# A change to a kernel

A Trainium2 kernel in raw Bass. Each change is traced through the code before it is run; then its result is given, and at the end why.

## The inputs

From the reference program:

~~~python
D_MODEL = 1024
BATCH = 1
SEQ = 1024
DEPTH = 1
DEC_BATCH = 8
DEC_SEQ = 8
PAST_LEN = 8192
PAGE_SIZE = 128
D_MIX = D_MODEL
W_A = D_MIX // 2
W_B = D_MIX - W_A
H_A = 8
H_B = 8
HD_B = W_B // H_B
D_IN = 2 * W_A + 2 * W_B
D_FF = 4 * D_MODEL
CONV_A_WIDTH = 31
CONV_B_WIDTH = 4
RG_C = 8.0
EPS = 1e-6
kernel_name = "hymba_conformer_rglru_adaln_decoder_step"
_drawn_inputs = setup_inputs
def setup_inputs(seed: int = 0) -> dict:
    key = jax.random.key(seed)
    ks = jax.random.split(key, 40)
    f32 = jnp.float32
    def nrm(k, shape, scale):
        return jax.random.normal(k, shape, f32) * scale
    u = jax.random.uniform(ks[0], (DEPTH, W_B), f32, 0.9, 0.999)
    a_base = u ** (1.0 / RG_C)
    lru_lambda = jnp.log(a_base) - jnp.log1p(-a_base)
    return {
        "x_prompt": nrm(ks[1], (BATCH, SEQ, D_MODEL), 1.0),
        "x_sample": nrm(ks[2], (DEC_BATCH, DEC_SEQ, D_MODEL), 1.0),
        "c_prompt": nrm(ks[3], (BATCH, D_MODEL), 1.0),
        "c_sample": nrm(ks[4], (DEC_BATCH, D_MODEL), 1.0),
        "state_conv_a": nrm(ks[5], (DEPTH, DEC_BATCH, CONV_A_WIDTH - 1, W_A), 1.0),
        "state_conv_b": nrm(ks[6], (DEPTH, DEC_BATCH, CONV_B_WIDTH - 1, W_B), 1.0),
        "state_lru_h": nrm(ks[7], (DEPTH, DEC_BATCH, W_B), 0.5),
        "w_ada": nrm(ks[8], (DEPTH, D_MODEL, 6 * D_MODEL), D_MODEL ** -0.5),
        "b_ada": nrm(ks[9], (DEPTH, 6 * D_MODEL), 0.02),
        "g_mix": 1.0 + nrm(ks[10], (DEPTH, D_MODEL), 0.02),
        "w_in": nrm(ks[11], (DEPTH, D_MODEL, D_IN), D_MODEL ** -0.5),
        "b_in": nrm(ks[12], (DEPTH, D_IN), 0.02),
        "conv_a_w": nrm(ks[13], (DEPTH, CONV_A_WIDTH, W_A), CONV_A_WIDTH ** -0.5),
        "conv_a_b": nrm(ks[14], (DEPTH, W_A), 0.02),
        "ln_a_g": 1.0 + nrm(ks[15], (DEPTH, W_A), 0.02),
        "ln_a_b": nrm(ks[16], (DEPTH, W_A), 0.02),
        "conv_b_w": nrm(ks[17], (DEPTH, CONV_B_WIDTH, W_B), CONV_B_WIDTH ** -0.5),
        "conv_b_b": nrm(ks[18], (DEPTH, W_B), 0.02),
        "w_gate_a": nrm(ks[19], (DEPTH, H_B, HD_B, HD_B), HD_B ** -0.5),
        "b_gate_a": nrm(ks[20], (DEPTH, W_B), 0.02),
        "w_gate_x": nrm(ks[21], (DEPTH, H_B, HD_B, HD_B), HD_B ** -0.5),
        "b_gate_x": nrm(ks[22], (DEPTH, W_B), 0.02),
        "lru_lambda": lru_lambda,
        "w_out": nrm(ks[23], (DEPTH, D_MIX, D_MODEL), D_MIX ** -0.5),
        "g_ffn": 1.0 + nrm(ks[24], (DEPTH, D_MODEL), 0.02),
        "w_up": nrm(ks[25], (DEPTH, D_MODEL, D_FF), D_MODEL ** -0.5),
        "w_down": nrm(ks[26], (DEPTH, D_FF, D_MODEL), D_FF ** -0.5),
        "g_final": 1.0 + nrm(ks[27], (D_MODEL,), 0.02),
    }
def setup_inputs(seed=0):
    import zlib
    import numpy as np
    out = dict(_drawn_inputs(seed))
    spreads = {}
    factors = {'g_mix': 2.956,
     'conv_a_b': 8.0,
     'ln_a_g': 22.406,
     'ln_a_b': 23.601,
     'b_gate_a': 8.0,
     'b_gate_x': 8.0,
     'g_ffn': 3.649,
     'g_final': 9.787}
    for name, (base, spread) in spreads.items():
        noise = np.random.default_rng([zlib.crc32(name.encode()), seed]).standard_normal(out[name].shape)
        drawn = base * np.exp(spread * noise) if base else spread * noise
        out[name] = __import__('jax').numpy.asarray(drawn.astype(out[name].dtype))
    for name, factor in factors.items():
        out[name] = (out[name] * factor).astype(out[name].dtype)
    return out
~~~

## The kernel

This version passes the check below. Parts that the changes do not touch are left out, as marked.

~~~python
from contextlib import ExitStack
import concourse.bass as bass
from concourse import mybir
F32 = mybir.dt.float32
F32R = mybir.dt.float32r
ALU = mybir.AluOpType
ACT = mybir.ActivationFunctionType
AX = mybir.AxisListType
P = 128
D = 1024
KD = D // P
SEQ = 1024
NB, TB = 8, 8
SMP = NB * TB
TOK = SEQ + SMP
NT = SEQ // P + 1
WA = 512
J = WA // P
KA, KB = 31, 4
FF = 4096
FI = 4
NBLK = FF // (FI * P)
CH = 384
# ... lines 24 to 29 stand in the diff
RB_P = KB - 1 + SEQ
RB_S = KB - 1 + TB
RB_W = RB_P + NB * RB_S
STEPS_A = KA + 1
EPS = 1e-6
# ... lines 35 to 39 left out
GW = 512
# ... lines 41 to 43 left out
ADA_S = 4
# ... lines 45 to 47 left out
W_OUT0 = 16
W_MLP0 = W_OUT0 + KD
def trunk(nc, x_prompt, x_sample, c_prompt, c_sample, state_conv_a, state_conv_b, state_lru_h,
# ... lines 51 to 54 left out
    with ctx:
        def sb(name, shape, dt=F32):
            return ctx.enter_context(nc.sbuf_tensor(name, shape, dt))
# ... lines 58 to 70 left out
        ident = sb("ident", [P, P])
        mean_w = sb("mean_w", [P, P])
        par = sb("par", [P, N_PAR])
        caw = sb("caw", [P, KA * J])
        mod = sb("mod", [P, 48, 9])
        sc_m = sb("sc_m", [P, KD, 9])
        sc_f = sb("sc_f", [P, KD, 9])
        pick = sb("pick", [P, 9])
        c_sig_t = sb("c_sig_t", [P, KD, 9])
        c_t = sb("c_t", [P, KD, 9])
        h_end = sb("h_end", [P, J, 9])
        h0 = sb("h0", [P, NB, J])
        hb = sb("hb", [P, 2, J])
        k4 = sb("k4", [P, 2, J])
        sp = sb("sp", [P, 5, J])
# ... lines 86 to 91 stand in the diff
        rr = shared([("tail_a", [P, J, NB * (KA - 1)], F32)],
                    [("gt_tok", [P, 2, KD, SMP], F32)])
        tail_a, gt_tok = rr["tail_a"], rr["gt_tok"]
        rs = shared([("h_st", [9, WA], F32)], [("ada_late", [P, 4, KD, P], F32)],
                    [("w_hi", [P, 2, D], F32R), ("w_lo", [P, 2, D], F32R)])
        h_st, ada_late, w_hi, w_lo = (rs[n] for n in ("h_st", "ada_late", "w_hi", "w_lo"))
        stk = sb("stk", [P, KD, P], F32R)
        rx = shared([("conv_a_below", [P, J, TOK], F32), ("smp_prod", [P, 2, SMP, KA], F32)],
                    [("conv_a", [P, J, TOK], F32), ("gel", [P, J, TOK], F32)],
                    [("x2", [P, NT, D], F32)])
        conv_a, smp_prod, gel, x2 = rx["conv_a"], rx["smp_prod"], rx["gel"], rx["x2"]
        rh = shared([("ada0", [P, ADA0, KD, GW], F32)],
                    [("tmp_a", [P, KD, TOK], F32), ("tmp_b", [P, KD, TOK], F32)],
                    [("act_hi", [P, KD, TOK], F32R), ("act_lo", [P, KD, TOK], F32R)])
        ada0, act_hi, act_lo = rh["ada0"], rh["act_hi"], rh["act_lo"]
        tmp_a, tmp_b = rh["tmp_a"], rh["tmp_b"]
        rw = shared([("ld_sa", [120, 2, WA], F32), ("ld_c", [9, 2, D], F32),
                     ("ld_par", [P, 3, P], F32), ("ld_sb", [NB * (KB - 1), WA], F32)],
                    [("lru", [P, J, TOK], F32), ("ga", [P, J, GA_W], F32), ("rec", [P, J, RB_W], F32),
# ... lines 111 to 116 left out
        lru, ga, rec, sg, wb_hi, wb_lo = (rw[n] for n in ("lru", "ga", "rec", "sg", "wb_hi", "wb_lo"))
        tail_p = rw["tail_p"]
        cb = ga[:, :, 0:TOK]
# ... lines 120 to 127 left out
        sq, relu, relu2, stage, xn = rt["sq"], rt["relu"], rt["relu2"], rt["stage"], rt["xn"]
        ps = ctx.enter_context(nc.psum_tensor("ps", [P, 8, 512], F32))
# ... lines 130 to 132 left out
        raw_in = [sem("raw_in0"), sem("raw_in1")]
# ... lines 134 to 136 left out
        late_used, late_mod = sem("late_used"), sem("late_mod")
        staged_out = sem("staged_out")
# ... lines 139 to 153 left out
        hi_ready, lo_ready = sem("hi_ready"), sem("lo_ready")
# ... lines 155 to 158 left out
        gated, tails = sem("gated"), sem("tails")
        st_tr, st_cp = sem("st_tr"), sem("st_cp")
        gate_a, gate_x = sem("gate_a"), sem("gate_x")
        a_done, th_done, q_done, m_done, h_done, yb_done = (
            sem(n) for n in ("a_done", "th_done", "q_done", "m_done", "h_done", "yb_done"))
        k_done = sem("k_done")
        mean_done, xc_done, sq_done, var_done, sd_done, xs_done, sig_done, ya_done = (
            sem(n) for n in ("mean_done", "xc_done", "sq_done", "var_done", "sd_done", "xs_done",
                             "sig_done", "ya_done"))
        yhi_done, ylo_done = sem("yhi_done"), sem("ylo_done")
        yah_done, yal_done, a2_done, hend_done = (sem(n) for n in ("yah_done", "yal_done", "a2_done", "hend_done"))
        gt_mm, gt_cp = sem("gt_mm"), sem("gt_cp")
        tile_done, rmw_done = sem("tile_done"), sem("rmw_done")
# ... lines 172 to 180 left out
        wdown_v = w_down[0].rearrange("(n p) d -> n p d", p=P)
        wup_v = w_up[0].rearrange("(k p) n -> p k n", p=P)
        raw_k = raw[:, :, :].rearrange("p s (k n) -> p s k n", n=P)
        xs_rows = x_sample.rearrange("b t d -> (b t) d")
        ys_rows = y_sample.rearrange("b t d -> (b t) d")
# ... lines 186 to 192 stand in the diff
        def wait(eng, s, value):
            if not isinstance(value, int) or value > 0:
                eng.wait_ge(s, value)
        def wait_apart(eng, s, value):
            eng.wait_ge(pool_set, 1)
# ... lines 198 to 203 stand in the diff
            q, k = u // KD, u % KD
            return k, slice(q * GW, (q + 1) * GW), 2 + u % 6
        xu = xn[:, :, :].rearrange("p s (h c) -> p (s h) c", c=GW)
        xs = xu[:, 0, :].rearrange("p (k c) -> p k c", c=SMP)
        block = ctx.enter_context(nc.Block())
        @block.sync
        def _(sp):
            def load_x(t):
                src = x_prompt[0, t * P:(t + 1) * P, :] if t < NT - 1 else xs_rows
                sp.dma_start(x2[0:rows[t], t, :], src).then_inc(x_in[t], 16)
            def load_piece(n_ge, slot, src, view):
                wait(sp, lo_ready, n_ge)
                dst = raw_k[:, slot, :, :] if view else raw[:, slot, :]
                sp.dma_start(dst, src).then_inc(raw_in[slot], 16)
            def load_ada(m, i):
                wait(sp, ada_lo, 4 * m + i - 1)
                sp.dma_start(raw_ada[:, i % 2, :].rearrange("p (k n) -> p k n", n=GW),
                             wada_v[:, 2 * i:2 * i + 2, bass.ds(m * GW + ADA0 * GW, GW)]).then_inc(ada_in[i % 2], 16)
            sp.wait_ge(c_in, 32)
# ... lines 223 to 231 left out
            sp.wait_ge(nlo_even, KD + 1)
            sp.wait_ge(nlo_odd, KD)
# ... lines 234 to 244 left out
            def load_late(a):
                for i in range(4):
                    wait(sp, late_used, 4 * (a - 1) + i + 1)
                    at = (ADA0 + ADA_S + a) * GW + i * P
                    sp.dma_start(ada_late[:, i, :, :], wada_v[:, :, at:at + P]).then_inc(late_in[i], 16)
            def load_out(k):
                load_piece(W_OUT0 + k - 1, k % 2, w_out[0, k * P:(k + 1) * P, :], False)
            load_out(0)
            load_out(1)
            sp.wait_ge(strip_a, 2 * J * NC)
            sp.wait_ge(strip_b, 2 * J * NC)
            load_late(0)
            for k in range(2, 6):
# ... lines 258 to 270 stand in the diff
            def mlp(b, last):
                n = W_MLP0 + 2 + 8 * b
                down_piece(n, b, 0, 0)
                down_piece(n + 1, b, 1, 1)
                load_piece(n + 1, 0, wup_v[:, :, bass.ds(b * (FI * P) + 2 * P, P)], True)
# ... lines 276 to 283 left out
            with sp.Fori(0, NBLK - 1) as b:
                mlp(b, False)
            mlp(NBLK - 1, True)
            sp.wait_ge(hi_ready, W_MLP0 + 8 * NBLK)
            sp.wait_ge(lo_ready, W_MLP0 + 8 * NBLK)
            sp.dma_start(raw[:, 0, :], g_final.partition_broadcast(P)).then_inc(gf_in, 16)
            for t in range(NT):
                sp.wait_ge(fin_y, t + 1)
                dst = y_prompt[0, t * P:(t + 1) * P, :] if t < NT - 1 else ys_rows
                sp.dma_start(dst, x2[0:rows[t], t, :]).then_inc(stored, 16)
            sp.wait_ge(stored, 16 * NT)
        @block.gpsimd
        def _(pool):
            pool.memset(ident[:, :], 0.0).then_inc(pool_ord, 1)
# ... lines 298 to 305 left out
            def lo(n, slot, dst, hi):
                pool.wait_ge(hi_ready, n + 1)
                pool.tensor_tensor(dst, raw[:, slot, :], hi.bitcast(F32), ALU.subtract).then_inc(lo_ready, 1)
            def strip_lo(n, slot, used, count):
                wait(pool, used, count)
                lo(n, slot, w_lo[:, slot, :], w_hi[:, slot, :])
            def split_ada(q, slot):
                pool.wait_ge(ada_hi, q + 1)
                pool.tensor_tensor(aw_lo[:, slot, :], raw_ada[:, slot, :],
                                   aw_hi[:, slot, :].bitcast(F32), ALU.subtract).then_inc(ada_lo, 1)
            strip_lo(0, 0, strip_a, 0)
            strip_lo(1, 1, strip_b, 0)
            for p in range(KD):
                pool.wait_ge(mh_a, p + 1)
                k, cols, _ = unit(2 * p + 1)
                pool.tensor_tensor(act_lo[:, k, cols], xu[:, (2 * p + 1) % 4, :], act_hi[:, k, cols].bitcast(F32),
                                   ALU.subtract).then_inc(nlo_odd, 1)
            def product(j):
                pool.wait_ge(evac_b, NC * (j + 1))
                pool.wait_ge(evac_a, NC * (j + 1))
                pool.tensor_tensor(ga[:, j, KA - 1:GA_P], ga[:, j, KA - 1:GA_P], sg[:, 0:SEQ],
                                   ALU.mult).then_inc(ga_ready, 1)
                pool.tensor_tensor(ga_s[:, j, :, KA - 1:GA_S], ga_s[:, j, :, KA - 1:GA_S],
                                   sg[:, SEQ:TOK].rearrange("p (b t) -> p b t", t=TB),
                                   ALU.mult).then_inc(ga_ready, 1)
            def sample_taps(j, slot):
                pool.wait_ge(ga_ready, 2 * j + 3)
                wait(pool, smp_sum, j - 1)
# ... lines 334 to 363 left out
            pool.tensor_copy(tail_p[:, :, :], ga[:, :, SEQ:GA_P]).then_inc(tails, 1)
# ... lines 365 to 370 left out
            pool.tensor_copy(tail_bp[:, :, :], rec[:, :, SEQ:RB_P]).then_inc(tails, 1)
# ... lines 372 to 377 left out
            def w_out_lo(k):
                pool.wait_ge(lo_ready, W_OUT0 + k)
                lo(W_OUT0 + k, k % 2, wb_lo[:, LO_SLOT[k], :], wb_hi[:, k, :])
            pool.wait_ge(convb_tap, 2 * KB * J)
            pool.wait_ge(var_done, NC)
# ... lines 383 to 389 stand in the diff
                    pool.wait_ge(ada_evac, ADA0 + ADA_S)
# ... lines 391 to 403 stand in the diff
            lo(W_MLP0, 0, w_lo[:, 0, :], w_hi[:, 0, :])
            lo(W_MLP0 + 1, 1, w_lo[:, 1, :], w_hi[:, 1, :])
            def mlp(b, last):
                n = W_MLP0 + 2 + 8 * b
# ... lines 408 to 421 left out
        def _(act):
            ordered = [0]
            def own(ins):
                ordered[0] += 1
                ins.then_inc(act_ord, 1)
                act.wait_ge(act_ord, ordered[0])
# ... lines 428 to 448 left out
            act.activation(stk[:, :, 0:9], c_t[:, :, :], ACT.Copy).then_inc(c_cp, 1)
# ... lines 450 to 455 left out
            def modulate(n, t, scale, shift0, slot, lo_sem, free):
                hf = xn[:, slot, :].rearrange("p (k c) -> p k c", c=P)
                if t < NT - 1:
                    act.wait_ge(tr_done, n + 1)
                    wait(act, lo_sem, free)
# ... lines 461 to 467 left out
                act.activation(act_hi[:, :, t * P:t * P + rows[t]], hf[:, :, 0:rows[t]], ACT.Copy).then_inc(nhi_done, 1)
            def hi(n, slot, dst, loaded):
                act.wait_ge(raw_in[slot], loaded)
                act.activation(dst, raw[:, slot, :], ACT.Copy).then_inc(hi_ready, 1)
            def strip_hi(n, slot, used, count):
                wait(act, used, count)
                hi(n, slot, w_hi[:, slot, :], 16 * (n // 2 + 1))
            def group_rows(g, bank):
                act.activation(ada_rows[:, :], ps[:, bank, :], ACT.Copy).then_inc(rows_out, 1)
# ... lines 477 to 500 left out
            for g, w in ((0, w_gate_a), (1, w_gate_x)):
                for half in range(2):
                    at = slice(64 * half, 64 * half + 64)
# ... lines 504 to 616 left out
            for s in range(2):
                act.wait_ge(raw_in[s], 32)
                act.activation(w_hi[:, s, :], raw[:, s, :], ACT.Copy).then_inc(hi_ready, 1)
# ... lines 620 to 624 left out
            def squares(c):
                t0, w = c * CH, CW[c]
                act.wait_ge(xc_done, c + 1)
                act.wait_ge(ada_used, 4 * ADA_S)
                act.activation(xsq[:, :, t0:t0 + w], conv_a[:, :, t0:t0 + w], ACT.Square).then_inc(sq_done, 1)
# ... lines 630 to 650 left out
            def deviation(c):
                t0, w = c * CH, CW[c]
                act.wait_ge(var_done, c + 1)
                act.activation(rstd[:, t0:t0 + w], ps[:, 5 + c, 0:w], ACT.Sqrt, bias=eps[:, :]).then_inc(sd_done, 1)
            def gate_act(dst, bank, ready, j, g, done):
                act.wait_ge(ready, NC * j + 2)
                act.activation(dst[:, 0:2 * CH].rearrange("p (a b) -> p a b", b=CH), ps[:, bank:bank + 2, 0:CH], ACT.Tanh,
                               scale=0.5, bias=hb[:, g, j:j + 1]).then_inc(done, 2)
                act.wait_ge(ready, NC * j + 3)
                act.activation(dst[:, 2 * CH:TOK], ps[:, bank + 2, 0:CW[2]], ACT.Tanh,
                               scale=0.5, bias=hb[:, g, j:j + 1]).then_inc(done, 1)
            def recurrence(j):
                gate_act(m_t[j], 0, gate_a, j, 0, evac_a)
                act.wait_ge(evac_a, NC * (2 * J + j + 1))
                act.activation(a_t[j], m_t[j], ACT.Exp, scale=k4[:, 1, j:j + 1], bias=k4[:, 1, j:j + 1]).then_inc(a_done, 1)
                act.wait_ge(a_done, j + 1)
                act.activation(m_t[j], m_t[j], ACT.Tanh, scale=k4[:, 0, j:j + 1], bias=k4[:, 0, j:j + 1]).then_inc(th_done, 1)
                gate_act(gx_t[j], 3, gate_x, j, 1, evac_b)
            def staged(n, dst, bank, r):
                act.wait_ge(st_tr, n + 1)
                act.activation(dst, ps[0:r, bank, :], ACT.Copy).then_inc(st_cp, 1)
                act.wait_ge(st_cp, n + 1)
            def w_out_hi(k):
                hi(W_OUT0 + k, k % 2, wb_hi[:, k, :], 16 * ((W_OUT0 + k) // 2 + 1))
            half_rows = 4 * (KA - 1)
            def staged_a(h):
                staged(1 + h, stage[0:half_rows, h, :], 6, half_rows)
                act.dma_start(ca_sample[0, 4 * h:4 * h + 4].rearrange("b s c -> (b s) c"),
                              stage[0:half_rows, h, :]).then_inc(staged_out, 16)
# ... lines 680 to 683 left out
            w_out_hi(0)
            w_out_hi(1)
            recurrence(0)
            staged(0, stage[0:KA - 1, 2, :], 6, KA - 1)
            act.dma_start(ca_prompt[0, 0], stage[0:KA - 1, 2, :]).then_inc(staged_out, 16)
# ... lines 689 to 691 left out
            w_out_hi(2)
            recurrence(2)
            staged(3, stage[64:64 + KB - 1, 2, :], 6, KB - 1)
            act.dma_start(cb_prompt[0, 0], stage[64:64 + KB - 1, 2, :]).then_inc(staged_out, 16)
            w_out_hi(3)
            recurrence(3)
# ... lines 698 to 737 stand in the diff
                act.wait_ge(gt_mm, first + 2)
# ... lines 739 to 754 stand in the diff
                    strip_hi(W_MLP0 + 1, 1, strip_b, 0)
                if t > 0:
                    modulate(t - 1, t - 1, sc_f, M_SHF, 1, nlo_done, t - 1)
                def free():
                    act.wait_ge(rmw_done, t + 1)
                    wait(act, tr_done, t)
                norm(n, t, x2, xn[:, 0, :], free)
            modulate(NT - 1, NT - 1, sc_f, M_SHF, 1, nlo_done, 0)
            def mlp(b, last):
                n = W_MLP0 + 2 + 8 * b
                half = W_MLP0 // 2 + 1 + 4 * b
                def down(i, at, slot):
                    hi(n, slot, wb_hi[:, i, :], 16 * (half + at // 2 + 1))
                def strip(at, slot, count):
                    wait(act, up_done, count)
                    hi(n, slot, w_hi[:, slot, :], 16 * (half + at // 2 + 1))
                def relu_sq(i):
                    for c in range(NC):
# ... lines 773 to 775 left out
                        wait(act, r2_done, 12 * b + q - 1)
                        act.activation(r, ps[:, up_bank(i, c), 0:CW[c]], ACT.Relu).then_inc(up_evac, 1)
                        act.wait_ge(up_evac, 12 * b + q + 1)
                        if c < 2:
                            act.activation(wb_hi[:, FI + i, c * CH:(c + 1) * CH], r, ACT.Square).then_inc(ffhi_done, 1)
                        else:
                            act.activation(wb_hi[:, FI + i, c * CH:SEQ], r[:, 0:PROMPT2], ACT.Square)
                            act.activation(stk[:, i, 0:SMP], r[:, PROMPT2:CW[c]], ACT.Square).then_inc(ffhi_done, 1)
# ... lines 784 to 804 left out
            for t in range(NT):
                r = rows[t]
                act.wait_ge(rmw_done, NT * (NBLK + 1) - NT + t + 1)
# ... lines 808 to 811 left out
        def _(dve):
            ordered = [0]
            def own(ins):
                ordered[0] += 1
                ins.then_inc(dve_ord, 1)
                dve.wait_ge(dve_ord, ordered[0])
            dve.wait_ge(c_sig, 1)
            dve.tensor_tensor(c_t[:, :, :], ps[:, 0, 0:9 * KD].rearrange("p (k c) -> p k c", c=9), c_sig_t[:, :, :],
                              ALU.mult).then_inc(c_silu, 1)
            dve.wait_ge(pool_set, 1)
            dve.tensor_scalar(stk[:, :, :], ident[:, :].unsqueeze(1).broadcast_to([P, KD, P]), 0.0, None,
                              ALU.mult).then_inc(c_zero, 1)
            dve.tensor_tensor(pick[:, :], ident[:, 0:9], ident[:, C_LO:C_LO + 9], ALU.add).then_inc(c_zero, 1)
# ... lines 825 to 827 left out
            dve.tensor_copy(h0[:, :, :], ps[:, 1, 256:288].rearrange("p (b j) -> p b j", j=J)).then_inc(par_cp, 1)
# ... lines 829 to 832 left out
            dve.tensor_tensor(stk[:, :, C_LO:C_LO + 9], c_t[:, :, :],
                              stk[:, :, 0:9].bitcast(F32), ALU.subtract).then_inc(c_cp, 1)
# ... lines 835 to 918 left out
            for p in range(KD):
                k, cols, _ = unit(2 * p)
                dve.wait_ge(mf_a, p + 1)
                dve.tensor_copy(act_hi[:, k, cols], xu[:, 2 * p % 4, :]).then_inc(mh_d, 1)
# ... lines 923 to 927 left out
                dve.tensor_tensor(act_lo[:, k, cols], xu[:, 2 * p % 4, :], act_hi[:, k, cols].bitcast(F32),
                                  ALU.subtract).then_inc(nlo_even, 1)
# ... lines 930 to 943 left out
            dve.tensor_tensor(act_lo[:, :, SEQ:TOK], xs, act_hi[:, :, SEQ:TOK].bitcast(F32),
                              ALU.subtract).then_inc(nlo_even, 1)
            def conv(src, src_s, width, taps, out, j, done, bias_col, base):
                out_s = out[:, j, SEQ:TOK].rearrange("p (b t) -> p b t", t=TB)
                for k in range(width):
                    w = taps(k)
                    win, win_s = src[:, j, k:k + SEQ], src_s[:, j, :, k:k + TB]
                    if k == 0:
                        bias = par[:, bass.ds(bias_col + j, 1)]
                        dve.tensor_scalar(out[:, j, 0:SEQ], win, w, bias, ALU.mult, ALU.add).then_inc(done, 1)
                        dve.tensor_scalar(out_s, win_s, w, bias, ALU.mult, ALU.add).then_inc(done, 1)
                    else:
                        dve.wait_ge(done, 2 * width * j + 2 * k - 1 + base)
                        dve.scalar_tensor_tensor(out=out[:, j, 0:SEQ], in0=win, scalar=w, in1=out[:, j, 0:SEQ],
                                                 op0=ALU.mult, op1=ALU.add).then_inc(done, 1)
                        dve.wait_ge(done, 2 * width * j + 2 * k + base)
                        dve.scalar_tensor_tensor(out=out_s, in0=win_s, scalar=w, in1=out_s,
                                                 op0=ALU.mult, op1=ALU.add).then_inc(done, 1)
            acc = [ps[:, 2 + 2 * n:4 + 2 * n, :].rearrange("p a b -> p (a b)") for n in range(2)]
            def conv_a_tile(j):
                out, out_s, bias = conv_a[:, j, 0:SEQ], conv_a[:, j, SEQ:TOK], par[:, bass.ds(C_CAB + j, 1)]
                for k in range(KA):
                    w, win, a = caw[:, bass.ds(j + k * J, 1)], ga[:, j, k:k + SEQ], acc[k % 2]
                    if k == 0:
                        dve.tensor_scalar(a, win, w, bias, ALU.mult, ALU.add).then_inc(conva_tap, 1)
                    elif k == 1:
                        dve.tensor_scalar(a, win, w, None, ALU.mult).then_inc(conva_tap, 1)
                    else:
                        if k == KA // 2:
                            dve.wait_ge(smp_ready, j + 1)
                            dve.tensor_reduce(out_s, smp_prod[:, j % 2, :, :], AX.X, ALU.add).then_inc(smp_sum, 1)
                        dve.wait_ge(conva_tap, STEPS_A * j + k - 1)
                        dve.scalar_tensor_tensor(out=out if k == KA - 1 else a, in0=win, scalar=w, in1=a,
                                                 op0=ALU.mult, op1=ALU.add).then_inc(conva_tap, 1)
                dve.wait_ge(conva_tap, STEPS_A * j + KA)
                dve.tensor_tensor(out, out, acc[1], ALU.add).then_inc(conva_tap, 1)
# ... lines 980 to 987 left out
            def centre(c):
                t0, w = c * CH, CW[c]
                dve.wait_ge(mean_done, c + 1)
                dve.tensor_tensor(conv_a[:, :, t0:t0 + w], conv_a[:, :, t0:t0 + w], over_tiles(ps[:, 2 + c, 0:w], w),
                                  ALU.subtract).then_inc(xc_done, 1)
            for j in range(J):
                dve.wait_ge((evac_a, evac_b)[j % 2], NC * (J + 1 + j // 2))
                conv(rec, rec_s, KB, lambda k: par[:, C_CBW + j + k * J:C_CBW + j + k * J + 1], cb, j, convb_tap, C_CBB, 0)
                for c in ((), (0,), (1, 2), ())[j]:
                    centre(c)
            def normalise(c):
                t0, w = c * CH, CW[c]
                dve.wait_ge(sd_done, c + 1)
                own(dve.reciprocal(rstd[:, t0:t0 + w], rstd[:, t0:t0 + w]))
                dve.tensor_tensor(conv_a[:, :, t0:t0 + w], conv_a[:, :, t0:t0 + w], over_tiles(rstd[:, t0:t0 + w], w),
# ... lines 1003 to 1013 stand in the diff
            gated_input(0)
            normalise(2)
            for j in range(1, J):
                gated_input(j)
            def firsts(ap):
# ... lines 1019 to 1058 stand in the diff
                              b_late, ALU.add).then_inc(late_mod, 1)
            dve.wait_ge(ada_evac, ADA0 + ADA_S)
            dve.wait_ge(late_mod, 1)
            scales(sc_f, M_SCF, C_GFFN)
            def add_tile(t, bank, first):
                src = ps[:, bank:bank + 2, :].rearrange("p a b -> p (a b)")
                if t < NT - 1:
                    dve.tensor_tensor(src, src, gt_p[:, :], ALU.mult).then_inc(gated, 1)
                    dve.wait_ge(gated, first + 1)
                    dve.tensor_tensor(x2[:, t, :], x2[:, t, :], src, ALU.add).then_inc(rmw_done, 1)
                else:
                    dve.tensor_tensor(src[0:SMP], src[0:SMP], gt_s[:, :], ALU.mult).then_inc(gated, 1)
                    dve.tensor_tensor(src[SMP:P], src[SMP:P], gt_s[:, :], ALU.mult).then_inc(gated, 1)
                    dve.wait_ge(gated, first + 2)
                    dve.tensor_tensor(x2[0:SMP, t, :], x2[0:SMP, t, :], src[0:SMP], ALU.add).then_inc(gated, 1)
                    dve.wait_ge(gated, first + 3)
                    dve.tensor_tensor(x2[0:SMP, t, :], x2[0:SMP, t, :], src[SMP:P], ALU.add).then_inc(rmw_done, 1)
            GATED = NT - 1 + 3
            dve.wait_ge(gt_cp, 2)
            dve.wait_ge(sc_done, 2)
            for t in range(NT):
# ... lines 1080 to 1086 stand in the diff
                scale_rows(n, t, x2, xn[0:rows[t], 0, :])
            modulate(NT - 1, NT - 1, sc_f, M_SHF, 1, NT - 1, nlo_done)
            def squares(b):
                for q in range(12):
                    i, c = q // NC, q % NC
                    r, f = relu[:, q % 2, 0:CW[c]], relu2[:, q % 2, 0:CW[c]]
                    dve.wait_ge(up_evac, 12 * b + q + 1)
                    dve.tensor_tensor(f, r, r, ALU.mult).then_inc(r2_done, 1)
                    dve.wait_ge(r2_done, 12 * b + q + 1)
                    dve.wait_ge(ffhi_done, 12 * b + q + 1)
                    n = CH if c < 2 else PROMPT2
                    cols = slice(c * CH, c * CH + n)
                    ins = dve.tensor_tensor(wb_lo[:, FI + i, cols], f[:, 0:n], wb_hi[:, FI + i, cols].bitcast(F32),
                                            ALU.subtract)
                    if c == 2:
                        ins = dve.tensor_tensor(stk[:, i, SMP:P], f[:, PROMPT2:CW[c]], stk[:, i, 0:SMP].bitcast(F32),
                                                ALU.subtract)
                    ins.then_inc(fflo_done, 1)
# ... lines 1105 to 1117 left out
            def final(t):
# ... lines 1119 to 1121 left out
                dve.scalar_tensor_tensor(out=x2[0:r, t, :], in0=x2[0:r, t, :], scalar=ssq[0:r, 2, t:t + 1],
                                         in1=raw[0:r, 0, :], op0=ALU.mult, op1=ALU.mult).then_inc(fin_y, 1)
# ... lines 1124 to 1128 left out
        def _(pe):
# ... lines 1130 to 1153 left out
            def turn(n, t, src):
                pe.wait_ge(xn_done, NT + n + 1)
                if n >= 2:
                    pe.wait_ge(hf_d, n - 1)
                    pe.wait_ge(hf_a, hfa(n - 2))
                b, r = bank_pair(n), rows[t]
                for k in range(KD):
                    last = nc.tensor.transpose(ps[:, b + k // 4, (k % 4) * P:(k % 4) * P + r],
                                               src[0:r, k * P:(k + 1) * P], ident[0:r, 0:r])
                last.then_inc(tr_done, 1)
# ... lines 1164 to 1180 left out
            def turn9(g):
                pe.wait_ge(rows_out, g + 1)
                for i in range(4):
                    at = P + 36 * g + 9 * i
# ... lines 1185 to 1190 left out
            def group_turn0(g):
                pe.wait_ge(rows_out, g + 1)
                for i in range(4):
                    at = P + 36 * g + 9 * i
# ... lines 1195 to 1271 left out
            def first_step():
                for u in range(4, 14):
                    turn_unit(u)
                for c in range(NC):
                    pe.wait_ge(nlo_even, (4, 8, 9)[c])
                    pe.wait_ge(nlo_odd, (4, 8, 8)[c])
                    for s, done in ((0, strip_a), (1, strip_b)):
                        if c == 0:
                            pe.wait_ge(hi_ready, s + 1)
                            pe.wait_ge(lo_ready, s + 1)
# ... lines 1282 to 1296 left out
            def turn_state(n, bank, r, src):
                wait(pe, st_cp, n)
                for j in range(J):
                    last = nc.tensor.transpose(ps[0:r, bank, j * P:(j + 1) * P], src(j), ident[:, :])
                last.then_inc(st_tr, 1)
# ... lines 1302 to 1309 left out
            def late_piece(a, i):
                pe.wait_ge(late_in[i], 16 * (a + 1))
                at = 36 * a + 9 * i
# ... lines 1313 to 1334 left out
            def gates(row0, bank_p, bank_s):
                for k in range(KD):
                    g = mod[:, row0 + k, :]
                    last = mm(ps[:, bank_p + k // 4, (k % 4) * P:(k % 4 + 1) * P], g[:, 0:1].broadcast_to([P, P]),
                              ident[:, :], start=True, stop=True)
                last.then_inc(gt_mm, 1)
                for k in range(KD):
                    last = mm(ps[0:SMP, bank_s + k // 4, (k % 4) * P:(k % 4 + 1) * P],
                              gt_tok[:, int(row0 == M_GTF), k, :], ident[:, :],
                              start=True, stop=True)
                last.then_inc(gt_mm, 1)
            pe.wait_ge(evac_a, 3 * J * NC)
            pe.wait_ge(evac_b, 3 * J * NC)
# ... lines 1348 to 1355 stand in the diff
                    end = k == n_k - 1
                    if t < NT - 1:
                        ah, al = act_k(k)
                        for out, wh, wl in halves:
                            mm(out, ah, wh, start=(k == 0), stop=False)
                            mm(out, ah, wl, start=False, stop=False)
                        for out, wh, wl in halves:
                            last = mm(out, al, wh, start=False, stop=end)
                    else:
                        for out, wh, wl in halves:
                            mm(out, stk[:, k, :], wh, start=(k == 0), stop=False)
                            last = mm(out, stk[:, k, :], wl, start=False, stop=end)
                last.then_inc(tile_done, 1)
            def w_out_ready(k):
# ... lines 1370 to 1396 stand in the diff
                    at = (0, 1, 4, 7)[i]
                    pe.wait_ge(hi_ready, n + at + 1)
                    pe.wait_ge(lo_ready, n + at + 1)
                    if i == 1:
                        pe.wait_ge(rmw_done, NT * b + NT - 1)
                    for c in range(NC):
                        if first and i == 0:
                            if c < 2:
                                pe.wait_ge(rmw_done, NT - 1 + c)
                            if c == 2:
                                turn(NT - 1, NT - 1, xn[:, 0, :])
                            pe.wait_ge(nhi_done, min(3 * c + 3, NT))
                            pe.wait_ge(nlo_done, min(3 * c + 3, NT))
                        wait(pe, up_evac, 12 * b + 3 * i + c - 5)
# ... lines 1411 to 1416 left out
                for t in range(NT):
                    pe.wait_ge(rmw_done, NT * (b + 1) + max(t - 1, 0))
                    if t == 1:
                        pe.wait_ge(up_evac, 12 * b + 12)
                    def ready(k):
                        if t == 0:
                            pe.wait_ge(hi_ready, n + (3, 4, 6, 7)[k])
                            pe.wait_ge(lo_ready, n + (3, 4, 6, 7)[k])
# ... lines 1425 to 1456 left out
~~~

## The check

Each version is built for the chip and then run in the instruction-level simulator with its race detector on. The run must end, and the outputs must be finite and agree with the reference within bounds. A version can fail by a data race, a semaphore race, a deadlock, NaN or inf, wrong values, a read of memory that it has not written, or a refusal by the build. The simulator fills memory that was never written with NaN and refuses most reads of bytes that still belong to an earlier tile.

## Change 1, to the kernel above

~~~diff
--- before.py
+++ after.py
@@ -24,6 +24,7 @@
 NC = 3
 CW = [CH, CH, TOK - 2 * CH]
 PROMPT2 = SEQ - 2 * CH
+HALF = SEQ // 2
 GA_P = KA - 1 + SEQ
 GA_S = KA - 1 + TB
 GA_W = GA_P + NB * GA_S
@@ -86,6 +87,7 @@
         eps = sb("eps", [P, 1])
         ssq = sb("ssq", [P, 3, NT])
         h0_a = sb("h0_a", [P, NB])
+        h_mid = sb("h_mid", [P, J])
         raw = sb("raw", [P, 2, D])
         tail_b = sb("tail_b", [P, J, NB * (KB - 1)])
         tail_bp = sb("tail_bp", [P, J, KB - 1])
@@ -186,7 +188,8 @@
         rows = [P] * (NT - 1) + [SMP]
         a_t = [tmp_b[:, J + j, :] for j in range(J)]
         m_t = [tmp_a[:, J + j, :] for j in range(J)]
-        a2_t = [tmp_b[:, j, :] for j in range(J)]
+        g_t = [tmp_b[:, j, :] for j in range(J)]
+        a2 = sg
         gx_t = [tmp_a[:, j, :] for j in range(J)]
         xsq = lru
         LO_SLOT = (2, 3, 4, 7, 5, 6, 0, 1)
@@ -198,6 +201,8 @@
             eng.wait_ge(s, value)
         def up_bank(i, c):
             return 3 * (i % 2) + (c + 2) % NC
+        def out_bank(t):
+            return (0, 2, 4, 0, 2, 0, 2, 0, 2)[t]
         def bank_pair(n):
             return 6 if n % 2 == 0 else 4
         def unit(u):
@@ -258,13 +263,13 @@
                 load_out(k)
             for a in range(1, LATE):
                 load_late(a)
-            load_out(KD - 2)
-            load_out(KD - 1)
-            sp.wait_ge(yhi_done, J)
-            sp.wait_ge(ylo_done, J)
-            sp.wait_ge(yah_done, NC)
-            sp.wait_ge(yal_done, NC)
-            for t in range(NT):
+            sp.wait_ge(yah_done, 2)
+            sp.wait_ge(yal_done, 2)
+            for t in range(4):
+                load_x(t)
+            sp.wait_ge(yhi_done, 2 * J)
+            sp.wait_ge(ylo_done, 2 * J)
+            for t in range(4, NT):
                 load_x(t)
             def down_piece(n, b, i, slot):
                 load_piece(n - 1, slot, wdown_v[b * FI + i, :, :], False)
@@ -383,7 +388,8 @@
             for j in range(J):
                 w_out_lo(j)
                 pool.wait_ge(a_done, j + 1)
-                pool.tensor_tensor(a2_t[j], a_t[j], a_t[j], ALU.mult).then_inc(a2_done, 1)
+                wait(pool, q_done, j)
+                pool.tensor_tensor(a2[:, :], a_t[j], a_t[j], ALU.mult).then_inc(a2_done, 1)
                 if j == 2:
                     pool.wait_ge(st_tr, 3)
                     pool.wait_ge(ada_tr, ADA0 + ADA_S)
@@ -391,13 +397,14 @@
                     sample_gate(0, M_GTM)
             pool.wait_ge(evac_a, 2 * J * NC)
             pool.wait_ge(evac_b, 2 * J * NC)
+            pool.wait_ge(q_done, J)
+            for k in range(J, KD):
+                w_out_lo(k)
             for j in range(J):
-                pool.wait_ge(h_done, j + 1)
+                pool.wait_ge(h_done, J + j + 1)
                 pool.tensor_copy(h_end[:, j, 0:1], m_t[j][:, SEQ - 1:SEQ])
                 pool.tensor_copy(h_end[:, j, 1:9],
                                  m_t[j][:, SEQ:TOK].rearrange("p (b t) -> p b t", t=TB)[:, :, TB - 1]).then_inc(hend_done, 1)
-                for k in ((), (4,), (5,), (6, 7))[j]:
-                    w_out_lo(k)
             pool.wait_ge(late_mod, 1)
             sample_gate(1, M_GTF)
             pool.wait_ge(lo_ready, W_OUT0 + KD)
@@ -698,40 +705,51 @@
             staged(4, stage[32:32 + NB * (KB - 1), 2, :], 6, NB * (KB - 1))
             act.dma_start(cb_sample[0].rearrange("b s c -> (b s) c"),
                           stage[32:32 + NB * (KB - 1), 2, :]).then_inc(staged_out, 16)
-            for j in range(J):
-                act.wait_ge(q_done, j + 1)
-                act.activation(m_t[j], m_t[j], ACT.Sqrt).then_inc(m_done, 1)
-            def yb_hi(j):
-                act.wait_ge(yb_done, j + 1)
-                act.wait_ge(hend_done, j + 1)
-                act.activation(act_hi[:, J + j, 0:SEQ], gel[:, j, 0:SEQ], ACT.Copy)
-                act.activation(stk[:, J + j, 0:SMP], gel[:, j, SEQ:TOK], ACT.Copy).then_inc(yhi_done, 1)
-            def ya(c):
-                t0, w, n = c * CH, CW[c], CW[c] if c < 2 else PROMPT2
-                act.wait_ge(xs_done, c + 1)
+            def load_out(k):
+                act.wait_ge(lo_ready, W_OUT0 + k - 1)
+                act.dma_start(raw[:, k % 2, :], w_out[0, k * P:(k + 1) * P, :]).then_inc(raw_in[k % 2], 16)
+            def span(h):
+                return slice(0, HALF) if h == 0 else slice(HALF, TOK)
+            def roots(h):
+                for j in range(J):
+                    act.wait_ge(q_done, j + 1)
+                    act.activation(m_t[j][:, span(h)], m_t[j][:, span(h)], ACT.Sqrt).then_inc(m_done, 1)
+            def yb_hi(h, j):
+                act.wait_ge(yb_done, J * h + j + 1)
+                if h == 1:
+                    act.wait_ge(hend_done, j + 1)
+                at = slice(h * HALF, (h + 1) * HALF)
+                ins = act.activation(act_hi[:, J + j, at], gel[:, j, at], ACT.Copy)
+                if h == 1:
+                    ins = act.activation(stk[:, J + j, 0:SMP], gel[:, j, SEQ:TOK], ACT.Copy)
+                ins.then_inc(yhi_done, 1)
+            def ya(h):
+                act.wait_ge(xs_done, NC)
+                at = span(h)
                 for i in range(J):
-                    last = act.activation(conv_a[:, i, t0:t0 + w], conv_a[:, i, t0:t0 + w], ACT.Silu,
+                    last = act.activation(conv_a[:, i, at], conv_a[:, i, at], ACT.Silu,
                                           scale=par[:, C_LNG + i:C_LNG + i + 1], bias=par[:, C_LNB + i:C_LNB + i + 1])
                 last.then_inc(ya_done, 1)
-                act.wait_ge(ya_done, c + 1)
-                ins = act.activation(act_hi[:, 0:J, t0:t0 + n], conv_a[:, :, t0:t0 + n], ACT.Copy)
-                if c == 2:
+                act.wait_ge(ya_done, h + 1)
+                at = slice(h * HALF, (h + 1) * HALF)
+                ins = act.activation(act_hi[:, 0:J, at], conv_a[:, :, at], ACT.Copy)
+                if h == 1:
                     ins = act.activation(stk[:, 0:J, 0:SMP], conv_a[:, :, SEQ:TOK], ACT.Copy)
                 ins.then_inc(yah_done, 1)
+            roots(0)
+            w_out_hi(4)
+            w_out_hi(5)
+            roots(1)
+            load_out(6)
             ya(0)
-            act.wait_ge(h_done, 1)
-            w_out_hi(4)
-            yb_hi(0)
+            load_out(7)
+            yb_hi(0, 0)
+            yb_hi(0, 1)
+            w_out_hi(6)
+            yb_hi(0, 2)
+            w_out_hi(7)
+            yb_hi(0, 3)
             ya(1)
-            act.wait_ge(h_done, 2)
-            w_out_hi(5)
-            yb_hi(1)
-            ya(2)
-            act.wait_ge(h_done, 3)
-            w_out_hi(6)
-            yb_hi(2)
-            w_out_hi(7)
-            yb_hi(3)
             def gates_out(first, bank_p, bank_s):
                 act.wait_ge(gt_mm, first + 1)
                 act.activation(gt_p[:, :], ps[:, bank_p:bank_p + 2, :].rearrange("p a b -> p (a b)"), ACT.Copy).then_inc(gt_cp, 1)
@@ -739,16 +757,17 @@
                 act.wait_ge(xs_done, NC)
                 act.activation(gt_s[:, :], ps[0:SMP, bank_s:bank_s + 2, :].rearrange("p a b -> p (a b)"), ACT.Copy).then_inc(gt_cp, 1)
             gates_out(0, 4, 2)
+            for j in range(J):
+                yb_hi(1, j)
+            act.wait_ge(st_tr, 6)
+            act.activation(h_st[:, :], ps[0:9, 6, :], ACT.Copy).then_inc(st_cp, 1)
+            act.wait_ge(st_cp, 6)
             act.wait_ge(staged_out, 16 * 5)
+            act.dma_start(h_prompt[0], h_st[0:1, :]).then_inc(staged_out, 16)
+            act.dma_start(h_sample[0], h_st[1:9, :]).then_inc(staged_out, 16)
             act.wait_ge(sc_done, 2)
             for t in range(NT):
                 n = NT + t
-                if t == 1:
-                    act.wait_ge(st_tr, 6)
-                    act.activation(h_st[:, :], ps[0:9, 4, :], ACT.Copy).then_inc(st_cp, 1)
-                    act.wait_ge(st_cp, 6)
-                    act.dma_start(h_prompt[0], h_st[0:1, :]).then_inc(staged_out, 16)
-                    act.dma_start(h_sample[0], h_st[1:9, :]).then_inc(staged_out, 16)
                 if t == 3:
                     act.wait_ge(staged_out, 16 * 7)
                     strip_hi(W_MLP0, 0, strip_a, 0)
@@ -1003,11 +1022,11 @@
                                   ALU.mult).then_inc(xs_done, 1)
             def gated_input(j):
                 dve.wait_ge(evac_b, NC * (2 * J + j + 1))
-                dve.scalar_tensor_tensor(out=cb[:, j, :], in0=gx_t[j], scalar=1.0, in1=cb[:, j, :], op0=ALU.add,
+                dve.scalar_tensor_tensor(out=g_t[j], in0=gx_t[j], scalar=1.0, in1=cb[:, j, :], op0=ALU.add,
                                          op1=ALU.mult)
                 dve.wait_ge(a2_done, j + 1)
                 dve.wait_ge(th_done, j + 1)
-                dve.scalar_tensor_tensor(out=m_t[j], in0=a2_t[j], scalar=1.0, in1=m_t[j], op0=ALU.add,
+                dve.scalar_tensor_tensor(out=m_t[j], in0=a2[:, :], scalar=1.0, in1=m_t[j], op0=ALU.add,
                                          op1=ALU.mult).then_inc(q_done, 1)
             normalise(0)
             normalise(1)
@@ -1019,40 +1038,54 @@
                 return ap[:, SEQ:TOK].rearrange("p (b t) -> p b t", t=TB)[:, :, 0]
             dve.wait_ge(q_done, J)
             dve.wait_ge(a2_done, J)
-            for j in range(J):
-                own(dve.tensor_tensor(h0_a[:, :], firsts(a_t[j]), h0[:, :, j], ALU.mult))
-                own(dve.memset(firsts(a_t[j]), 0.0))
-                dve.wait_ge(m_done, j + 1)
-                own(dve.memset(m_t[j][:, 0:1], 1.0))
-                own(dve.scalar_tensor_tensor(out=cb[:, j, :], in0=m_t[j], scalar=0.5, in1=cb[:, j, :], op0=ALU.mult,
-                                             op1=ALU.mult))
-                own(dve.tensor_tensor(firsts(cb[:, j, :]), firsts(cb[:, j, :]), h0_a[:, :], ALU.add))
-                dve.tensor_tensor_scan(m_t[j], a_t[j], cb[:, j, :], 0.0, ALU.mult, ALU.add).then_inc(h_done, 1)
-                dve.wait_ge(h_done, j + 1)
-                dve.tensor_tensor(gel[:, j, :], m_t[j], gel[:, j, :], ALU.mult).then_inc(yb_done, 1)
-            def ya_lo(c):
-                t0, w = c * CH, CW[c]
-                dve.wait_ge(yah_done, c + 1)
-                n = w if c < 2 else PROMPT2
-                ins = dve.tensor_tensor(act_lo[:, 0:J, t0:t0 + n], conv_a[:, :, t0:t0 + n],
-                                        act_hi[:, 0:J, t0:t0 + n].bitcast(F32), ALU.subtract)
-                if c == 2:
+            def recur(h, j):
+                at = slice(0, HALF) if h == 0 else slice(HALF, TOK)
+                dve.wait_ge(m_done, J * h + j + 1)
+                if h == 0:
+                    own(dve.memset(m_t[j][:, 0:1], 1.0))
+                else:
+                    own(dve.tensor_tensor(h0_a[:, :], firsts(a_t[j]), h0[:, :, j], ALU.mult))
+                    own(dve.memset(firsts(a_t[j]), 0.0))
+                own(dve.scalar_tensor_tensor(out=g_t[j][:, at], in0=m_t[j][:, at], scalar=0.5, in1=g_t[j][:, at],
+                                             op0=ALU.mult, op1=ALU.mult))
+                if h == 1:
+                    dve.scalar_tensor_tensor(out=g_t[j][:, HALF:HALF + 1], in0=a_t[j][:, HALF:HALF + 1],
+                                             scalar=h_mid[:, j:j + 1], in1=g_t[j][:, HALF:HALF + 1],
+                                             op0=ALU.mult, op1=ALU.add)
+                    own(dve.tensor_tensor(firsts(g_t[j]), firsts(g_t[j]), h0_a[:, :], ALU.add))
+                dve.tensor_tensor_scan(m_t[j][:, at], a_t[j][:, at], g_t[j][:, at], 0.0, ALU.mult,
+                                       ALU.add).then_inc(h_done, 1)
+                dve.wait_ge(h_done, J * h + j + 1)
+                if h == 0:
+                    dve.tensor_copy(h_mid[:, j:j + 1], m_t[j][:, HALF - 1:HALF])
+                dve.tensor_tensor(gel[:, j, at], m_t[j][:, at], gel[:, j, at], ALU.mult).then_inc(yb_done, 1)
+            def ya_lo(h):
+                at = slice(h * HALF, (h + 1) * HALF)
+                dve.wait_ge(yah_done, h + 1)
+                ins = dve.tensor_tensor(act_lo[:, 0:J, at], conv_a[:, :, at], act_hi[:, 0:J, at].bitcast(F32), ALU.subtract)
+                if h == 1:
                     ins = dve.tensor_tensor(stk[:, 0:J, SMP:P], conv_a[:, :, SEQ:TOK],
                                             stk[:, 0:J, 0:SMP].bitcast(F32), ALU.subtract)
                 ins.then_inc(yal_done, 1)
-            def yb_lo(j):
-                dve.wait_ge(yhi_done, j + 1)
-                dve.tensor_tensor(act_lo[:, J + j, 0:SEQ], gel[:, j, 0:SEQ], act_hi[:, J + j, 0:SEQ].bitcast(F32),
-                                  ALU.subtract)
-                dve.tensor_tensor(stk[:, J + j, SMP:P], gel[:, j, SEQ:TOK], stk[:, J + j, 0:SMP].bitcast(F32),
-                                  ALU.subtract).then_inc(ylo_done, 1)
+            def yb_lo(h, j):
+                at = slice(h * HALF, (h + 1) * HALF)
+                dve.wait_ge(yhi_done, J * h + j + 1)
+                ins = dve.tensor_tensor(act_lo[:, J + j, at], gel[:, j, at], act_hi[:, J + j, at].bitcast(F32),
+                                        ALU.subtract)
+                if h == 1:
+                    ins = dve.tensor_tensor(stk[:, J + j, SMP:P], gel[:, j, SEQ:TOK], stk[:, J + j, 0:SMP].bitcast(F32),
+                                            ALU.subtract)
+                ins.then_inc(ylo_done, 1)
+            for j in range(J):
+                recur(0, j)
             ya_lo(0)
-            yb_lo(0)
+            for j in range(J):
+                yb_lo(0, j)
+            for j in range(J):
+                recur(1, j)
             ya_lo(1)
-            yb_lo(1)
-            ya_lo(2)
-            yb_lo(2)
-            yb_lo(3)
+            for j in range(J):
+                yb_lo(1, j)
             dve.wait_ge(late_used, 4 * LATE)
             b_late = par[:, C_BADA + ROW_L:C_BADA + 48].unsqueeze(2).broadcast_to([P, 48 - ROW_L, 9])
             dve.tensor_tensor(mod[:, ROW_L:48, :], ps[:, 7, 0:9 * (48 - ROW_L)].rearrange("p (r c) -> p r c", c=9),
@@ -1080,7 +1113,7 @@
                 n = NT + t
                 dve.wait_ge(x_in[t], 32)
                 dve.wait_ge(tile_done, t + 1)
-                add_tile(t, 0 if t % 2 == 0 else 2, t)
+                add_tile(t, out_bank(t), t)
                 if t > 0:
                     modulate(t - 1, t - 1, sc_f, M_SHF, 1, t - 1, nlo_done)
                 wait(dve, tr_done, t)
@@ -1348,8 +1381,10 @@
             pe.wait_ge(st_cp, 5)
             pe.wait_ge(tails, 3)
             gates(M_GTM, 4, 2)
-            def tile_product(t, bank, n_k, act_k, ready, slots):
+            def tile_product(t, bank, n_k, act_k, ready, slots, middle=None):
                 for k in range(n_k):
+                    if middle is not None and k == n_k // 2:
+                        middle()
                     ready(k)
                     halves = [(ps[:, bank + h, :], wb_hi[:, k, h * 512:(h + 1) * 512],
                                wb_lo[:, slots[k], h * 512:(h + 1) * 512]) for h in range(2)]
@@ -1370,27 +1405,33 @@
                 pe.wait_ge(hi_ready, W_OUT0 + k + 1)
                 pe.wait_ge(lo_ready, W_OUT0 + k + 1)
             for t in range(NT):
-                wait(pe, rmw_done, t - 1)
-                if t == 0:
-                    pe.wait_ge(yhi_done, J)
-                    pe.wait_ge(ylo_done, J)
-                if t % NC == 0 or t == NT - 1:
-                    pe.wait_ge(yah_done, min(t // NC + 1, NC))
-                    pe.wait_ge(yal_done, min(t // NC + 1, NC))
+                if t >= 3:
+                    pe.wait_ge(rmw_done, t - 2 if t < 5 else t - 1)
+                if t % 4 == 0 and t < NT - 1:
+                    h = t // 4
+                    pe.wait_ge(yhi_done, J * (h + 1))
+                    pe.wait_ge(ylo_done, J * (h + 1))
+                    pe.wait_ge(yah_done, h + 1)
+                    pe.wait_ge(yal_done, h + 1)
                 if t == 1:
                     pe.wait_ge(gt_cp, 2)
-                tile_product(t, 0 if t % 2 == 0 else 2, KD,
+                tile_product(t, out_bank(t), KD,
                              lambda k: (act_hi[:, k, t * P:(t + 1) * P], act_lo[:, k, t * P:(t + 1) * P]),
-                             w_out_ready if t == 0 else lambda k: None, LO_SLOT)
-                if t > 0:
-                    if t == 1:
-                        pe.wait_ge(hend_done, J)
-                        for j in range(J):
-                            last = nc.tensor.transpose(ps[0:9, 4, j * P:(j + 1) * P], h_end[:, j, :], ident[:, :])
-                        last.then_inc(st_tr, 1)
-                    if t == 2:
-                        pe.wait_ge(st_cp, 6)
-                    turn(t - 1, t - 1, xn[:, 0, :])
+                             w_out_ready if t == 0 else lambda k: None, LO_SLOT,
+                             (lambda: turn(2, 2, xn[:, 0, :])) if t == 4 else None)
+                if t == 1:
+                    pe.wait_ge(hend_done, J)
+                    for j in range(J):
+                        last = nc.tensor.transpose(ps[0:9, 6, j * P:(j + 1) * P], h_end[:, j, :], ident[:, :])
+                    last.then_inc(st_tr, 1)
+                if t == 2:
+                    pe.wait_ge(late_mod, 1)
+                    pe.wait_ge(st_cp, 6)
+                if t == 3:
+                    pe.wait_ge(rmw_done, 3)
+                if t >= 2:
+                    n = t - 2 + (t > 3)
+                    turn(n, n, xn[:, 0, :])
             def mlp(b, first):
                 n = W_MLP0 + 8 * b
                 for i in range(FI):
~~~

### Trace

1. The diff, hunk by hunk.
- `HALF` = 512; `h_mid` [P, J] added.
- `a2_t` becomes `g_t` (tmp_b[0:J]); the square goes to one buffer, `a2 = sg`.
- `out_bank(t)` = (0,2,4,0,2,0,2,0,2).
- sync: loads of w_out 6 and 7 removed; x tiles 0..3 load after `yah_done`/`yal_done` 2, tiles 4..8 after `yhi_done`/`ylo_done` 8.
- pool: waits on `q_done`; w_out lows 4..7 move ahead of the `h_end` copies.
- act: `load_out`, `roots`, `yb_hi`, `ya` by halves; `h_st` evacuated from bank 6 before the tile loop.
- dve: `gated_input` writes `g_t`; `recur`, `ya_lo`, `yb_lo` by halves; `add_tile` uses `out_bank`.
- pe: new banks, waits and turn schedule; `middle` hook; `h_end` transposes in bank 6.

2. Is the single `a2` overwritten early? Pool runs `wait(pool, q_done, j)` before square j, and `q_done` j comes from the instruction that read square j-1. DVE waits `a2_done` j+1. For j=1: pool needs `q_done` 1, DVE had `a2_done` 1 from j=0. No cycle, no overwrite.

3. Can wb_lo or wb_hi pieces land on live `ga` or `sg`? Exact offsets lie partly in left-out lines. `w_out_hi(4)` follows `roots(0)`, whose last wait is `q_done` 4; pool has `pool.wait_ge(q_done, J)` before k=4. By then every `cb` and `a2` read is complete, as ScalarE and VectorE queues are strict FIFO (PSUM page of the Trainium skill).

4. Overlay of act_hi on tmp_a and act_lo on tmp_b. `ya(0)` writes act_hi[0:J, 0:512], the bytes of gx_t, after act saw `q_done` 4. `ya_lo(0)` writes g_t columns 0..511 after all four `recur(0, j)`. `yb_hi(0, j)` overwrites m_t[j][0:512] after `yb_done` j+1, which follows the scan, the `h_mid` copy and the product. `yb_hi(1, j)` adds `hend_done` j+1, so column 1023 has been copied. `yb_lo(0, j)` overwrites a_t columns 0..511 only; `recur(1, j)` reads from 512. These hold.

5. The carry. In `recur(1, j)`, g[512] += a[512]·h_mid, then the scan starts from 0.0 at column 512: h[512] = g[512] + a[512]·h[511], as before. `firsts(a_t)` is zeroed after `h0_a` is taken from it. `h_mid` is written in `recur(0, j)`, with later DVE completions waited on (`dve_ord`) before the read. Arithmetic agrees.

6. raw slots. act `load_out(6)` waits `lo_ready` 21, so piece 20 in slot 0 is consumed; its `raw_in[0]` increment reaches 192, what `w_out_hi(6)` waits for (16·(22//2+1)). `load_out(7)` waits 22 for piece 21. Pool can reach lo(4) and lo(5) because hi 4 and 5 are issued earlier on act. No stall.

7. x2 on conv_a and gel. Tiles 0..3 cover words 0..4095, inside conv_a's 4352; `yah_done` 2 and `yal_done` 2 end its readers. Tile 4 starts at 4096 and reaches gel, held by `yhi_done` 8 and `ylo_done` 8.

8. PE tile loop, banks.
- t=0: banks 0,1. t=1: banks 2,3, after `gt_cp` 2. t=2: banks 4,5, after the same wait.
- t=1 transposes h_end into bank 6 after `st_cp` 5; DVE's late reads are in bank 7.
- t=2: turn(0) in 6,7 after `late_mod` 1 and `st_cp` 6.
- t=3: banks 0,1 after `rmw_done` 1; turn(1) in 4,5 after `rmw_done` 3, so tile 2 has left.
- t=4: banks 2,3 after `rmw_done` 2; turn(2) mid-product in 6,7, then n = 4-2+1 = 3.
- t=5: banks 0,1 after 4 (tile 3). t=6: banks 2,3 after 5. t=7: banks 0,1 after 6. t=8: banks 2,3 after 7 (tile 6); then turn(7).

9. Progress of that loop: PE waits `rmw_done` 3 before turn(1); DVE reaches add_tile(2) after modulate(0), which needs turn(0), done at t=2. turn(2) needs scale_rows(2), which needs turn(1). No deadlock shows.

10. What follows t=8? Before the change the even tile 8 sat in banks 0,1 and tile 7 in 2,3. Now tile 7 is in 0,1 and tile 8 in 2,3. The first `mlp` block is unchanged, and `up_bank(i, c)` = 3·(i%2) + (c+2)%3, so i=0 gives banks 2, 0, 1 for c=0, 1, 2. Its waits are:
`if c < 2: pe.wait_ge(rmw_done, NT - 1 + c)`.
For c=0 this is `rmw_done` ≥ 8: tiles 0..7 added. Bank 2 now holds tile 8, whose add raises `rmw_done` to 9.

11. Does another wait cover tile 8 at c=0? The remaining ones are `hi_ready` 25 and `lo_ready` 25 (strip hi is issued at act's t=3), `nhi_done` 3 and `nlo_done` 3 (tiles 0..2), and `wait(pe, up_evac, -5)`, which is no wait. PE's preceding turn(7) waits `xn_done` for n=7, which comes from scale_rows(7), issued by DVE before add_tile(8). None implies `rmw_done` 9. Lines 1411 to 1416 are left out; the printed act side reads the product from `ps[:, up_bank(i, c), ...]`, so its target is bank 2, and the waits of this step are the ones printed ahead of it.

12. What runs on the other side? DVE, after scale_rows(7), does `add_tile(8, 2, 8)`: it multiplies src[0:64] and src[64:128] in banks 2,3 in place, waits `gated`, then reads them twice. PE leaves turn(7) about when scale_rows(7) ends and issues the c=0 strip into bank 2. Both touch bank 2 on all quadrants with no order. The PSUM page of the Trainium skill makes a TensorE write beside a VectorE access in one bank and quadrant a collision. The old numbering made `NT - 1 + c` exact: c=0 needed tile 7, c=1 tile 8. The swapped parity breaks c=0, while c=1 waits for 9 to reach bank 0, more than it needs.

13. Weighing: halves, overlays, carry, raw reuse and progress close on printed lines. The unclosed place is tile 8 in banks 2,3 against the first up-projection strip into bank 2, guarded only by `rmw_done` 8. No increment orders the two on any schedule, so the race detector should report it; wrong sample rows would be the later consequence. The forecast is a data race on PSUM bank 2.

Verdict before the run: it fails with a data race (chance of passing: 5 in 100).

### Result

The version failed with a data race.

~~~text
PsumBankConflict: PSUM bank conflict (core 0): DVE READ(ps) and the earlier PE WRITE(ps) both use PSUM bank 2, partitions 0-31, and nothing orders them: the earlier instruction is PE instruction #2089 and engine DVE is only synchronized with PE instructions through #2079.
Prior Instruction I-5602 :  PE Matmult out=[dt.float32@ps_set+1024:[[4096, 128], [1, 384]]] in=[dt.float32r@act_lo_set:[[8704, 128], [1, 384]], dt.float32r@w_hi_set:[[2048, 128], [1, 128]]] start_tensor_calc=False stop_tensor_calc=False tile_size=(128, 128) tile_position=(0, 0) 
Current Instruction I-2756 : DVE TensorTensor wait:S[tile_done]>=9 out=[dt.float32@ps_set+1024:[[4096, 64], [1, 1024]]] in=[dt.float32@ps_set+1024:[[4096, 64], [1, 1024]], dt.float32@gt_s_set:[[1024, 64], [1, 1024]]] op=AluOpType.mult  update:S[gated]++1
~~~

## Trying a fix

Steps 10 to 12 found it. The message's PE write `ps_set+1024` is `up_bank(0, 0)`, bank 2; the DVE read, waiting for `tile_done` 9, is `add_tile` of tile 8. The c=0 strip needs `rmw_done` 9, because `out_bank(8)` is 2.

~~~diff
--- before.py
+++ after.py
@@ -1443,6 +1443,6 @@
                     for c in range(NC):
                         if first and i == 0:
-                            if c < 2:
-                                pe.wait_ge(rmw_done, NT - 1 + c)
+                            if c == 0:
+                                pe.wait_ge(rmw_done, NT)
                             if c == 2:
                                 turn(NT - 1, NT - 1, xn[:, 0, :])
~~~

PE now enters bank 2 only after tile 8's last add, and the same wait covers tile 7 in bank 0 and the later strips. That add needs `tile_done` 9 and `scale_rows(7)`, neither of which waits for `mlp`, so no cycle arises. `turn(NT - 1, ...)` still follows at c=2. The remaining risk is a fault in the MLP or the outputs that the early stop hid; its printed counts are unchanged, so it weighs little. Chance of passing: 88 in 100.

The patched version passed the check.

The run confirms that with `rmw_done` 9 before the c=0 strip the race is gone and nothing else fails the check; the patched version was not run on a chip. It cures the fault with the order that the banks require. It gives up the overlap of that strip with tile 8's add and keeps the whole change. The printed code shows no other place to mend.

## Why change 1 failed

Two engines that touch one PSUM bank and quadrant need an order between their accesses, whichever bytes they use. The PSUM page of the Trainium skill says that a TensorE write at the same time as a VectorE access there raises `PSUM_COLLISION` and can give wrong data, so a chip is exposed.

Before the change parity protected these lines: tile 7 lay in bank 2, freed at 8, and tile 8 in bank 0, freed at 9, which is what `NT - 1 + c` counts.

The trace in hindsight. The trace's forecast was right, and steps 10 to 12 decided it. Step 11 rested in part on left-out lines for the matmul's target; the message's `ps_set+1024`, 384 columns, settles it as bank 2. Step 3 left the `ga` and `sg` offsets open, and the patched version's run reports no fault there in the simulator.

To carry over. When a change renumbers the PSUM banks of a loop's tiles, check the last tiles against the next phase's unchanged waits, whose counts encode which tile frees which bank.
